# A change to a kernel

A Trainium2 kernel in Tile. Each change is traced through the code before it is run; then its result is given, and at the end why.

## The inputs

From the reference program:

~~~python
D_MODEL = 2048
BATCH = 1
SEQ = 256
DEPTH = 2
N_A_LAYERS = DEPTH // 2
N_B_LAYERS = DEPTH - N_A_LAYERS
SSD_EXPAND = 2
SSD_D_INNER = SSD_EXPAND * D_MODEL
SSD_HEAD_DIM = 64
SSD_N_HEADS = SSD_D_INNER // SSD_HEAD_DIM
SSD_N_GROUPS = 8
SSD_HEADS_PER_GROUP = SSD_N_HEADS // SSD_N_GROUPS
SSD_D_STATE = 128
SSD_CONV_W = 4
SSD_CHUNK = 256
SSD_BC_DIM = SSD_N_GROUPS * SSD_D_STATE
SSD_CONV_DIM = SSD_D_INNER + 2 * SSD_BC_DIM
SSD_IN_DIM = SSD_D_INNER + SSD_CONV_DIM + SSD_N_HEADS
DIL_PATTERNS = ((128, 1), (512, 4), (2048, 16))
DIL_N_GROUPS = len(DIL_PATTERNS)
DIL_HEADS = 8
DIL_HEAD_DIM = 128
DIL_Q_WIDTH = DIL_N_GROUPS * DIL_HEADS * DIL_HEAD_DIM
DIL_OUT_WIDTH = DIL_HEADS * DIL_HEAD_DIM
DIL_IN_DIM = DIL_Q_WIDTH + DIL_OUT_WIDTH
DIL_KV_DIM = 2 * DIL_Q_WIDTH
DIL_BLOCK = 128
DEEPNORM_ALPHA = (2 * DEPTH) ** 0.25
DEEPNORM_BETA = (8 * DEPTH) ** -0.25
LN_EPS = 1e-5
RMS_EPS = 1e-5
kernel_name = "hybrid_yoco_ssd_dilated_alibi_deepnorm"
def setup_inputs(seed: int = 0) -> dict:
    key = jax.random.key(seed)
    ks = jax.random.split(key, 20)
    f32 = jnp.float32
    nA, nB, D = N_A_LAYERS, N_B_LAYERS, D_MODEL
    nrm = lambda k, shp, sc: jax.random.normal(k, shp, f32) * sc
    dt0 = jnp.exp(jax.random.uniform(ks[8], (nA, SSD_N_HEADS), f32,
                                     np.log(1e-3), np.log(1e-1)))
    return {
        "x": nrm(ks[0], (BATCH, SEQ, D), 1.0),
        "c": nrm(ks[1], (BATCH, D), 1.0),
        "ada_w": nrm(ks[2], (DEPTH, D, 3 * D), 0.1 * D ** -0.5),
        "ada_b": nrm(ks[3], (DEPTH, 3 * D), 0.01),
        "ln_g": 1.0 + nrm(ks[4], (DEPTH, D), 0.01),
        "ln_b": nrm(ks[5], (DEPTH, D), 0.01),
        "a_in_w": nrm(ks[6], (nA, D, SSD_IN_DIM), D ** -0.5),
        "a_conv_w": nrm(ks[7], (nA, SSD_CONV_W, SSD_CONV_DIM), SSD_CONV_W ** -0.5),
        "a_conv_b": nrm(ks[9], (nA, SSD_CONV_DIM), 0.01),
        "a_dt_bias": dt0 + jnp.log(-jnp.expm1(-dt0)),
        "a_A_log": jnp.log(jax.random.uniform(ks[10], (nA, SSD_N_HEADS), f32, 1.0, 16.0)),
        "a_D": 1.0 + nrm(ks[11], (nA, SSD_N_HEADS), 0.01),
        "a_norm_g": 1.0 + nrm(ks[12], (nA, SSD_D_INNER), 0.01),
        "a_out_w": nrm(ks[13], (nA, SSD_D_INNER, D), DEEPNORM_BETA * SSD_D_INNER ** -0.5),
        "kv_w": nrm(ks[14], (D, DIL_KV_DIM), D ** -0.5),
        "b_in_w": nrm(ks[15], (nB, D, DIL_IN_DIM), D ** -0.5),
        "b_out_w": nrm(ks[16], (nB, DIL_OUT_WIDTH, D), DEEPNORM_BETA * DIL_OUT_WIDTH ** -0.5),
    }
def setup_inputs(seed=0):
    import zlib
    import numpy as np
    out = dict(_drawn_inputs(seed))
    spreads = {}
    factors = {'ada_b': 6.572, 'ln_g': 4.032, 'ln_b': 3.886, 'a_conv_b': 8.0, 'a_D': 8.0, 'a_norm_g': 8.0}
    for name, (base, spread) in spreads.items():
        noise = np.random.default_rng([zlib.crc32(name.encode()), seed]).standard_normal(out[name].shape)
        drawn = base * np.exp(spread * noise) if base else spread * noise
        out[name] = __import__('jax').numpy.asarray(drawn.astype(out[name].dtype))
    for name, factor in factors.items():
        out[name] = (out[name] * factor).astype(out[name].dtype)
    return out
~~~

## The kernel

This version passes the check below. Parts that the changes do not touch are left out, as marked.

~~~python
import heapq
import random
from contextlib import ExitStack
import numpy as np
import concourse.bass as bass
import concourse.tile as tile
from concourse import mybir
from concourse._compat import with_exitstack
F32 = mybir.dt.float32
F32R = mybir.dt.float32r
I32 = mybir.dt.int32
AF = mybir.ActivationFunctionType
# ... lines 13 to 15 left out
DRAM = bass.MemoryType.DRAM
P = 128
L = 256
D = 2048
KT = D // P
DI = 4096
G = 8
HPG = 8
NH = 64
# ... lines 25 to 38 left out
CI, CC, CB, CT, CM, NCONST = 0, 128, 144, 240, 368, 624
NKEY = 768
WSUB = [("bc", g) for g in (2, 4, 6)]
CD, CA, NBIAS = 0, NKEY, 2 * NKEY
# ... lines 43 to 47 left out
        self.tiles = tiles
# ... lines 49 to 52 left out
def trunk(ctx, tc, xT, x, ada0, crow, par, cst, bias, lnrow, ada, wdt, win, wsub, wout, wkv, wk, wbin, wbout, out):
    nc = tc.nc
    del PINS[:]
    V, S, T = nc.vector, nc.scalar, nc.tensor
    cons = ctx.enter_context(tc.tile_pool(name="cons", bufs=1))
    wp = ctx.enter_context(tc.tile_pool(name="wp", bufs=3))
    act = ctx.enter_context(tc.tile_pool(name="act", bufs=1))
    sm = ctx.enter_context(tc.tile_pool(name="sm", bufs=2))
    dr = ctx.enter_context(tc.tile_pool(name="dr", bufs=2, space=DRAM))
    mm = ctx.enter_context(tc.tile_pool(name="mm", bufs=4, space=PSUM))
    aux = None
    def bcast(dst, src, off=0):
        nc.sync.dma_start(dst, bass.AP(tensor=src.tensor, offset=src.offset + off,
                                       ap=[[0, P], [1, dst.shape[-1]]]))
    cb_ = cons.tile([P, D], F32, name="cb_")
# ... lines 68 to 71 left out
    def pv(name):
        a, b = OFF[name]
        return prm[:, a - NB:b - NB]
    ident = cc[:, CI:CI + 128]
# ... lines 76 to 84 left out
    def load_piece(src, n=1):
        raw = wp.tile([P, 1024], F32, name="raw", bufs=6)
        for c_ in parts(1024, n):
            m = nc.sync.dma_start(raw[:, c_], src[:, c_])
            note("half" if n > 1 else "piece", m)
        return raw
    def split(raw, into=None, n=1):
        hi, lo = into or [wp.tile([P, 1024], F32R, name=n_, bufs=4) for n_ in ("whi", "wlo")]
        for c_ in parts(1024, n):
            a = S.activation(hi[:, c_], raw[:, c_], AF.Copy)
            m = V.tensor_tensor(lo[:, c_], raw[:, c_], hi[:, c_].bitcast(F32), op=ALU.subtract)
            if n > 1:
                note("low", m)
                note("high", a)
        return hi.rearrange("p (k n) -> p k n", k=2), lo.rearrange("p (k n) -> p k n", k=2)
    def stir(to, n, after=None):
# ... lines 101 to 104 left out
    jobs = []
# ... lines 106 to 111 left out
    def cm_piece(src, q, ps, ahi, alo, k0=0, k1=KT, raw=None, n=1):
        hi, lo = split(load_piece(src[q]) if raw is None else raw, n=n)
        for k in range(2):
            kt = 2 * q + k
            for n in range(8):
                n, late = n % 4, n // 4
# ... lines 118 to 126 left out
    def cm_part(part, ps, w, k, kt, both, high, first):
        hi, lo = w
# ... lines 129 to 138 left out
    def cm_wide(src, both, high, rate=(0, 1), k0=0):
        ps = acc_pair()
        for q in range(k0 // 4, KT // 4):
# ... lines 142 to 145 left out
            background(*rate)
        return ps
    def join(ps, dst):
        for n in range(2):
            S.activation(dst[:, n, :], ps[n][:, 1, :], AF.Copy)
            V.tensor_tensor(dst[:, n, :], ps[n][:, 0, :], dst[:, n, :], op=ALU.add)
    def cm_join(src, dst, rate=(0, 1)):
        join(cm_wide(src, xp, xhi, rate), dst)
    def tiles(ps):
        return [ps[n // 2][:, n % 2, :] for n in range(4)]
    def tm_piece(src, q, ps, ahi, alo, k0=0, k1=KT, raw=None, n=1):
        tm_mults(q, split(load_piece(src[q]) if raw is None else raw, n=n), ps, ahi, alo, k0, k1, range(2))
    def tm_mults(q, w, ps, ahi, alo, k0, k1, blocks):
        hi, lo = w
        for k in range(2):
            kt = 2 * q + k
            for b in blocks:
                h_, l_ = ahi(kt)[:, b * P:b * P + P], alo(kt)[:, b * P:b * P + P]
                begin = T.matmul(ps[b], h_, hi[:, k, :], start=kt == k0, stop=False)
                T.matmul(ps[b], h_, lo[:, k, :], start=False, stop=False)
                end = T.matmul(ps[b], l_, hi[:, k, :], start=False, stop=kt == k1 - 1)
        recent[0] = begin
        return end
    def tm_pair():
        return [mm.tile([P, 512], F32, name="acc") for _ in range(2)]
    def tm_chunk(src, ahi, alo, nk=KT, rate=(0, 1), k0=0, pre=None, keep=()):
        ps = tm_pair()
        n = nk // 2 - len(keep)
        for q in range(k0 // 2, n):
            if pre:
                pre(q)
            tm_piece(src, q, ps, ahi, alo, k0, nk)
            background(*rate)
        held = [(q, split(load_piece(src[q]), into=into)) for q, into in zip(range(n, nk // 2), keep)]
        for b in range(2):
            for q, w in held:
                tm_mults(q, w, ps, ahi, alo, k0, nk, (b,))
        return ps
    def split_act(dst_hi, dst_lo, val, hi_engine=None):
        S.activation(dst_hi, val, AF.Copy)
        V.tensor_tensor(dst_lo, val, dst_hi.bitcast(F32), op=ALU.subtract)
    sm.tile([P, 84], F32, name="pad", bufs=1)
    magic = cons.tile([P, 2], I32, name="magic")
    V.memset(magic, 0x5F3759DF)
    def rsqrt(v, tag):
        y = sm.tile(list(v.shape), F32, name=tag + "y")
        sh = sm.tile(list(v.shape), I32, name=tag + "s")
        V.tensor_scalar(sh, v.bitcast(I32), 1, None, op0=ALU.logical_shift_right)
        V.tensor_tensor(y.bitcast(I32), magic[:, :v.shape[1]], sh, op=ALU.subtract)
        t = sm.tile(list(v.shape), F32, name=tag + "t")
        for _ in range(3):
            V.tensor_tensor(t, y, y, op=ALU.mult)
            V.scalar_tensor_tensor(t, t, -0.5, v, op0=ALU.mult, op1=ALU.mult)
            V.scalar_tensor_tensor(y, t, 1.5, y, op0=ALU.add, op1=ALU.mult)
        return y
    KIND = ("shift", "scale", "gate")
    mod = [cons.tile([P, KT, 3], F32, name=f"mod{i}") for i in range(2)]
    gated = [dr.tile([D], F32, name=f"gated{i}", bufs=1) for i in range(2)]
    adab = cc[:, CB:CT].rearrange("p (i k j) -> p i k j", i=2, j=3)
    def shift(i, kt):
        return mod[i][:, kt, 0:1]
    def scale(i, kt):
        return mod[i][:, kt, 1:2]
    def ada_load(pool, layer, kind, ct):
        raw = pool.tile([P, D], F32, name="araw", bufs=2)
        for c_ in ada_loads(layer, kind, ct):
            m = nc.sync.dma_start(raw[:, c_], ada[layer, KIND.index(kind), ct][:, c_])
            note((kind, ct, layer), m)
        return raw
    def ada_parts(layer, kind, ct):
        if layer or kind == "gate" or ct > 1:
            return [slice(0, D)]
        return [slice(768 * i, 768 * i + 768) for i in range(2)] if ct else [slice(0, 512), slice(512, 1024), slice(1024, 1280)]
    def ada_loads(layer, kind, ct):
        return [slice(0, 1024)] if layer == ct == 0 and kind != "gate" else ada_parts(layer, kind, ct)
    def ada_dot(layer, kind, ct, raw, first=None, rest=None):
        j = KIND.index(kind)
        to = mod[layer][:, ct, j:j + 1]
        cuts = ada_parts(layer, kind, ct)
        n = len(cuts)
        if n == 1:
            V.scalar_tensor_tensor(raw, raw, 1.0, cb_, op0=ALU.mult, op1=ALU.mult, accum_out=to)
            return
        sums = ada_sums(ct, n)
        for i, c_ in enumerate(cuts):
            part = rest[:, j] if ct == 0 and i == 2 else raw[:, c_]
            note(("dot", ct), V.scalar_tensor_tensor(part, part, 1.0, cb_[:, c_], op0=ALU.mult,
                                                     op1=ALU.mult, accum_out=sums[:, j, i:i + 1]))
        if kind == "shift":
            V.tensor_copy(sums[:, :, n], adab[:, 0, ct, 0:2])
            m = mod[0][:, ct, 0:2]
            note(("dot", ct), V.tensor_reduce(m, sums, axis=AX.X, op=ALU.add))
            note(("dot", ct), V.tensor_tensor(m, first[1 - ct][0][:, :, 0], m, op=ALU.add))
    def ada_sums(ct, n):
        return mod[ct][:, :2 * n + 2, 2].rearrange("p (j i) -> p j i", j=2)
# ... lines 241 to 253 stand in the diff
            raw = loaded.pop(0)
            if i + 1 < len(cols):
                loaded.append(ada_load(pool, *cols[i + 1]))
            ada_dot(*cols[i], raw)
        jobs.extend(lambda i=i: step(i) for i in range(len(cols)))
    def drain():
        while jobs:
            jobs.pop(0)()
    def high_low():
        t = [act.tile([P, KT // 2, 2, L], F32R, name=f"act{i}") for i in range(2)]
        return Halves(t), Halves([x[:, :, 0, :] for x in t]), Halves([x[:, :, 1, :] for x in t])
    hp, hhi, hlo = high_low()
    with ExitStack() as cA:
        pa = cA.enter_context(tc.tile_pool(name="pa", bufs=1))
        y = [pa.tile([P, 2, 512], F32, name=f"y{g}") for g in range(G)]
        def as_cm(t):
            return t.rearrange("p b n -> p (b n)").rearrange("p (i l) -> p i l", i=4)
        dtT = pa.tile([P, 2, NH], F32, name="dtT")
        vv = pa.tile([P, 128], F32, name="vv")
# ... lines 273 to 288 stand in the diff
                S.activation(acc, ps, AF.Identity, bias=pv("convb")[:, ct:ct + 1], scale=w[:, 3:4])
                for j in (2, 1, 0):
                    o = 3 - j
                    V.scalar_tensor_tensor(acc[:, o:], ps[:, :L - o], w[:, j:j + 1], acc[:, o:],
                                           op0=ALU.mult, op1=ALU.add)
                S.activation(dst, acc, AF.Silu)
            def bc_conv(g, t):
                for i in range(2):
# ... lines 297 to 322 stand in the diff
                return hlo[:, kt, :]
            def product(kind, g, pre=None):
                src, k0, part = begun.get((kind, g), (None, 0, None))
# ... lines 326 to 337 stand in the diff
                    if g not in sz:
                        sz[g] = p0.tile([P, 2, 512], F32, name="sz")
                    for b in range(2):
                        if part is not None:
                            V.tensor_tensor(part[:, b, :], ps[b], part[:, b, :], op=ALU.add)
                        S.activation(sz[g][:, b, :], part[:, b, :] if part is not None else ps[b], AF.Silu)
                    return
                t = []
                for w in range(2):
                    ps = cm_wide(wsub[2 * WSUB.index((kind, g)) + w], hp, hhi, rate=R, k0=k0)
                    for n in range(2):
                        if part is None:
                            t.append(p0.tile([P, L], F32, name="ct", bufs=4))
                            S.activation(t[-1], ps[n][:, 1, :], AF.Copy)
                            V.tensor_tensor(t[-1], ps[n][:, 0, :], t[-1], op=ALU.add)
                        else:
                            t.append(part[:, 2 * w + n, :])
                            for i in range(2):
                                V.tensor_tensor(t[-1], ps[n][:, i, :], t[-1], op=ALU.add)
                bc_conv(g, t)
            with ExitStack() as c0:
                pe = c0.enter_context(tc.tile_pool(name="pe", bufs=2))
                ex = c0.enter_context(tc.tile_pool(name="ex", bufs=4, space=PSUM))
                first = [acc_pair(ex), acc_pair(ex)]
                cols = [(0, kind, kt) for kt in range(KT) for kind in ("scale", "shift")]
                raws, xts, late = [], {}, []
# ... lines 364 to 371 left out
                def h_step():
                    _, kind, kt = cols[h_step.i]
                    raw = raws[h_step.i]
# ... lines 375 to 381 left out
                    if kind == "shift":
                        if kt > 1:
                            ada_bias(0, slice(kt, kt + 1), slice(0, 2))
                        t = pe.tile([P, L], F32, name="htmp")
                        if kt > 1:
                            S.activation(t, xts[kt // 2][:, kt % 2, :], AF.Identity, bias=shift(0, kt), scale=scale(0, kt))
                            S.activation(hhi[:, kt, :], t, AF.Copy)
                        else:
                            note("hhi", S.activation(hhi[:, kt, :], xts[0][:, kt, :], AF.Identity, bias=shift(0, kt), scale=scale(0, kt)))
                            note(("dot", kt), V.tensor_scalar(t, xts[0][:, kt, :], scale(0, kt), shift(0, kt), op0=ALU.mult, op1=ALU.add))
# ... lines 392 to 404 stand in the diff
                            n = -2 if sum(o[0] == -2 for o in order) == sum(o[0] == -1 for o in order) else -1
                            order.append((n, sum(o[0] == n for o in order), False))
                        else:
# ... lines 408 to 414 stand in the diff
                        k, q, _ = order[len(pieces)]
                        pieces.append(load_piece(source[k][q], 2 if len(pieces) < 4 else 1))
                flat = [t.rearrange("p b n -> p (b n)") for t in (y[6], y[7], szt[1])]
                cw = [[flat[0][:, i * L:i * L + L] for i in range(4)] + [flat[1][:, i * L:i * L + L] for i in (2, 3)],
                      [flat[2][:, i * L:i * L + L] for i in range(4)]]
                rest = flat[1][:, :512].rearrange("p (j n) -> p j n", j=2)
                note("first", nc.sync.dma_start(cc[:, :CT], cst[:, :CT]))
# ... lines 422 to 464 left out
                def dt_product(raw):
                    raw = raw.rearrange("p (k n) -> p k n", n=NH)
                    pd = mm.tile([P, 2, L], F32, name="acc")
                    w = [wp.tile([P, 1024], F32R, name=n_, bufs=4).rearrange("p (k j n) -> p k j n", j=2, n=NH) for n_ in ("whi", "wlo")]
                    for i in range(2):
                        hi, r = w[i][:, :, 0, :], raw[:, 8 * i:8 * i + 8, :]
# ... lines 471 to 474 left out
                    row = pe.tile([P, L + NH], F32, name="dtrow", bufs=1)
# ... lines 476 to 479 left out
                    pt = mm.tile([P, 2, L], F32, name="acc")[:, 0, :128]
# ... lines 481 to 484 left out
                for i, (k, q, ends) in enumerate(order):
                    fetch_piece()
                    if i == 16:
                        note("later", nc.sync.dma_start(prm, par[:, NB:]))
                    if i == 20:
                        note("later", nc.sync.dma_start(cc[:, CT:], cst[:, CT:]))
# ... lines 491 to 497 stand in the diff
                    k0, k1 = (begin[k], 2 * q + 2 if ends else KT) if k in part else (0, KT)
                    if z:
                        tm_piece(source[k], q, pss[k], hh_, hl_, k0=k0, k1=k1, raw=pieces[i], n=2 if i < 4 else 1)
                    else:
                        cm_piece(source[k], q, pss[k], hhi, hlo, k0=k0, k1=k1, raw=pieces[i], n=2 if i < 4 else 1)
                    if ends:
                        del begin[k]
                        for w in range(2):
                            place = part[k][1][:, w, :] if z else part[k][1][:, 2 * w:2 * w + 2, :]
                            if k in done:
                                V.tensor_tensor(place, pss[k][w], place, op=ALU.add)
                            else:
                                S.activation(place, pss[k][w], AF.Copy)
# ... lines 511 to 515 left out
                f, half, low, dots = noted["first"], noted["half"], noted["low"], noted[("dot", 1)]
# ... lines 517 to 521 left out
                PINS.append((dots1[0].ins.name, noted["product"][LATE]))
                dot = noted[("dot", 0)]
                line = dot[:2] + dot[3:5] + dot[2:3] + dot[5:] + low[0:4:2] + noted["hlo"][:1] + low[4:5] + dots[:2] + low[6:7] + dots[2:] + \
                    low[1:4:2] + noted["hlo"][1:2] + low[5::2]
                PINS.extend(zip(line[1:], line))
                high, hhis = noted["high"], noted["hhi"]
                PINS.extend([(hhis[0], high[0]), (high[2], hhis[0]), (hhis[1], high[1]), (high[3], hhis[1])] +
# ... lines 529 to 539 stand in the diff
            aT = aT.rearrange("p (b h) -> p b h", b=2)
            V.scalar_tensor_tensor(e, vv, -1.0, vv, op0=ALU.mult, op1=ALU.max)
            S.activation(e, e, AF.Exp, scale=-1.0)
            V.tensor_scalar(s_, e, 2.0, None, op0=ALU.add)
            V.reciprocal(s_, s_)
# ... lines 545 to 553 left out
            pc = aux.tile([P, 512], F32, name="aux")[:, :192].rearrange("p (b h) -> p b h", b=3)
# ... lines 555 to 561 left out
            pr = aux.tile([P, 512], F32, name="aux")[:64, :L]
# ... lines 563 to 566 left out
            def stage1(g):
                pcb = aux.tile([P, 512], F32, name="aux")[:, :384].rearrange("p (a n) -> p a n", a=3)
# ... lines 569 to 575 left out
                for w in range(2):
# ... lines 577 to 585 left out
                    S.activation(seg, seg, AF.Exp, scale=-1.0)
                    V.tensor_tensor(seg.rearrange("p h b n -> p h (b n)"), seg.rearrange("p h b n -> p h (b n)"),
                                    cb[:, 0:2, :].rearrange("p b n -> p (b n)")[:, None, :].to_broadcast([P, 4, L]),
                                    op=ALU.mult)
                    segs.append(seg)
# ... lines 591 to 604 stand in the diff
                ss = sm.tile([P, 2], F32, name="ss")
                po = aux.tile([P, 512], F32, name="aux")
                T.matmul(po, cb[:, 2, :], xo, start=True, stop=True)
                V.tensor_tensor(xo.rearrange("p (h e) -> p h e", h=HPG), po.rearrange("p (h e) -> p h e", h=HPG),
                                dec[:, 1, g * HPG:(g + 1) * HPG, None].to_broadcast([P, HPG, 64]), op=ALU.mult)
                V.tensor_tensor(y[g][:, 1, :], xo, y[g][:, 1, :], op=ALU.add)
                for b in range(2):
                    py = aux2.tile([P, 512], F32, name="py")
# ... lines 613 to 619 left out
                V.tensor_scalar(ms, ss, 1.0 / 512, EPS, op0=ALU.mult, op1=ALU.add)
                return rsqrt(ms, "a")
            def stage3(g, rs):
                for b in range(2):
                    S.activation(y[g][:, b, :], y[g][:, b, :], AF.Copy, scale=rs[:, b:b + 1])
            product("z", 0)
# ... lines 626 to 641 stand in the diff
                if q == 2:
                    stage3(G - 2, rs)
# ... lines 644 to 671 stand in the diff
        u = [pu.tile([P, D], F32, name=f"u{b}") for b in range(2)]
        st = [sm.tile([P, 4, 6], F32, name=f"st{b}", bufs=1) for b in range(2)]
        def residual(c, ps, b, gate_, xres, stats):
            V.tensor_tensor(gate_[1], ps, gate_[0], op=ALU.mult)
            V.scalar_tensor_tensor(u[b][:, c], xres, ALPHA, gate_[1], op0=ALU.mult, op1=ALU.add)
            for i, d in enumerate(stats):
# ... lines 678 to 683 left out
        def ln_scale(blocks=(0, 1), stats=None, shift_too=True):
# ... lines 685 to 701 left out
            return r, nb
        cols1 = [(1, kind, kt) for kt in range(KT) for kind in ("scale", "shift")] + \
                [(1, "gate", kt) for kt in range(KT)]
        for n in range(4):
            ps = tm_chunk(wout[n], lambda kt: yhi[kt // 16][:, kt % 16, :], lambda kt: ylo[kt // 4][:, kt % 4, :],
# ... lines 707 to 713 stand in the diff
            for b in range(2):
                xr = pn.tile([P, 512], F32, name="xr", bufs=2)
                nc.sync.dma_start(xr, x[b * P:b * P + P, c])
                residual(c, ps[b], b, (gt, u[b][:, c]), xr, [st[b][:, n, :]])
            if n == 2:
                root_ahead(2, 1)
        drain()
# ... lines 721 to 732 left out
        def x_tiles(kt, pool, name, blocks=(0, 1)):
            pt = aux.tile([P, 512], F32, name="aux")[:, :P * len(blocks)]
# ... lines 735 to 754 left out
    pb = ctx.enter_context(tc.tile_pool(name="pb", bufs=1, reuse_waits="tile"))
# ... lines 756 to 758 left out
    with ExitStack() as cL:
        pl = cL.enter_context(tc.tile_pool(name="pl", bufs=3, reuse_waits="tile"))
        R = (2, 5)
        blocks = [(wk[6 * hq + 2 * g + w], kk[hq][:, g, 2 * w:2 * w + 2, :])
# ... lines 763 to 767 left out
        def open_block(b):
# ... lines 769 to 772 left out
            for q in range(NOPEN // 2):
                if b == 0:
                    ws.append([split(load_piece(src[q])) for src, _ in values[:2]])
                for ps, (hi, lo) in zip(pss, ws[q]):
                    for k in range(4):
                        low, k = k // 2, k % 2
                        h_, l_ = (t[:, 2 * q + k, b * P:b * P + P] for t in (xhi, xlo))
# ... lines 780 to 784 left out
        pss, ws = [[], []], []
# ... lines 786 to 790 left out
        for q in range(NOPEN // 2, KT // 2):
            for i in range(NOPEN if q == NOPEN // 2 else 2 * q + 4, min(2 * q + 6, KT)):
                x_tiles(i, pl, "xtmp")
            for ps, (src, _) in zip(pss, values):
# ... lines 795 to 802 stand in the diff
            values_out(tm_chunk(src, hx, lx, rate=R), dst)
        drain()
        ada_bias(1, slice(0, KT), slice(0, 2))
        for kt in range(KT):
            t = pl.tile([P, L], F32, name="htmp")
            S.activation(t, xhi[:, kt, :].bitcast(F32), AF.Identity, bias=shift(1, kt), scale=scale(1, kt))
            V.scalar_tensor_tensor(t, xlo[:, kt, :].bitcast(F32), scale(1, kt), t, op0=ALU.mult, op1=ALU.add)
            split_act(xhi[:, kt, :], xlo[:, kt, :], t)
        for n in range(4):
            cs_ = slice(512 * n, 512 * n + 512)
            lnr = [pl.tile([P, 512], F32, name=f"lnr{i}", bufs=2) for i in range(2)]
            for i in range(2):
                bcast(lnr[i], lnrow, i * D + 512 * n)
            for b in range(2):
                V.tensor_tensor(u[b][:, cs_], u[b][:, cs_], lnr[0], op=ALU.mult)
                V.tensor_tensor(u[b][:, cs_], u[b][:, cs_], lnr[1], op=ALU.add)
    cQ = ctx.enter_context(ExitStack())
    pc2 = cQ.enter_context(tc.tile_pool(name="pc2", bufs=2))
    aux2 = ctx.enter_context(tc.tile_pool(name="aux3", bufs=2, space=PSUM))
    bs = cb_[:, :NBIAS]
# ... lines 823 to 833 stand in the diff
            h = 4 * hq + i
            bi = pc2.tile([P, NKEY], F32, name="bi", bufs=2)
            for g, c in ((1, slice(0, P)), (2, slice(P, 2 * P)), (0, slice(2 * P, NKEY))):
                V.scalar_tensor_tensor(bi[:, c], dmat[:, c], SLOPES[g * H + h], amask[:, c], op0=ALU.mult, op1=ALU.add)
            bi = bi.rearrange("p (a k) -> p a k", a=3)
            pT = pc2.tile([P, 2, 4, P], F32, name="pT", bufs=1)
            for b in range(2):
                cb = slice(b * P, b * P + P)
                pq = aux.tile([P, 512], F32, name="aux")
# ... lines 843 to 869 left out
    def z_gate(hq, qq):
        for w in range(2):
            z = qq[:, 1, 2 * w:2 * w + 2, :]
            cm_join(wbin[2 * (6 + hq) + w], z)
            S.activation(z, z, AF.Silu)
        V.tensor_tensor(qq[:, 0], qq[:, 0], qq[:, 1], op=ALU.mult)
    qs = [queries(0)]
# ... lines 877 to 882 stand in the diff
    oglo = pb.tile([P, H, L], F32R, name="vt0")
    for hq in range(2):
        c = slice(4 * hq, 4 * hq + 4)
        split_act(oghi[:, c, :], oglo[:, c, :], qs[hq][:, 0])
    gt, lnt = (act.tile([P, 2, D], F32, name=f"act{i}") for i in range(2))
    bcast(gt[:, 0, :], gated[1])
# ... lines 889 to 899 left out
        ps = tm_chunk(wbout[n], *og, nk=H)
# ... lines 901 to 903 left out
    spare = {"hi": pb.tile([P, 3, 1024], F32R, name="kk1"), "lo": pb.tile([P, 3, 1024], F32R, name="vt1")}
    held = []
    for i in range(8):
        into = [spare[h][:, i, :] if i < 3 else pf.tile([P, 1024], F32R, name=f"{h}{i}") for h in ("hi", "lo")] \
# ... lines 908 to 910 left out
    rows = wp.tile([P, 1024], F32, name="raw", bufs=6)[:, :512]
# ... lines 912 to 917 left out
    ps = [tm_pair() for _ in range(2)]
# ... lines 919 to 932 left out
    for i, w in enumerate((slice(0, 256), slice(256, 512))):
        c = slice(1536 + w.start, 1536 + w.stop)
        half = (mm.tile([P, 512], F32, name="acc") if i else ps[1][1])[:, :w.stop - w.start]
        for q in range(4):
            hi, lo = held[4 + q]
            last = tm_mults(q, (hi[:, :, w], lo[:, :, w]), {1: half}, *og, 0, H, (1,))
        residual(c, half, 1, (gt[:, 0, c], gt[:, 1, c]), u[1][:, c], [st8[:, 3 + i, :]])
    po = [(aux if c % 2 else aux2).tile([P, 512], F32, name="aux" if c % 2 else "po") for c in range(4)]
# ... lines 941 to 943 left out
    for po_, c in chunks[-1:] + chunks[:-1]:
        k, c = c.start // 512, slice(c.start % 512, c.start % 512 + c.stop - c.start)
        first = T.matmul(po_, pick[:, k, :], rhi[:, c], start=True, stop=False)
# ... lines 947 to 973 left out
    n = 1
    for _, c in list(a.ap)[1:]:
        n *= c
    return n
# ... lines 978 to 985 stand in the diff
        n = _n(ins[0])
        if "float32r" in str(ins[0].dtype):
            return (n / 2400 + 0.0133 if n < 512 else 0.2268), 0.177 + n / 2400, None, 0
        if x.is_transpose:
# ... lines 990 to 995 left out
    ps = any(str(a.bass_ap.tensor.space) == bass.MemoryType.PSUM for a in ins + [o])
# ... lines 997 to 1012 left out
    __slots__ = ("i", "e", "occ", "lat", "tab", "nb", "pred", "succ", "allocs", "frees", "due", "at", "end", "left", "ready", "key")
def graph(ins):
    nodes, tiles, live, lastpe = [], {}, {}, {}
    for x in ins:
# ... lines 1017 to 1023 stand in the diff
        for a, w in [(a, False) for a in _aps(x.ins)] + [(a, True) for a in _aps(x.outs)]:
            b = a.bass_ap
            t = b.tensor
            if not hasattr(t, "tag"):
                continue
# ... lines 1029 to 1031 left out
            if psum or str(t.space) == bass.MemoryType.DRAM:
                mask, p0, p1 = 1, 0, 1
            else:
# ... lines 1035 to 1047 left out
                mask, p0, p1 = _masks[key]
# ... lines 1049 to 1078 left out
def build(ins, pools):
    nodes, tiles = graph(ins)
    ordinal, bytag = {}, {}
    for t, (tag, rec, first) in tiles.items():
# ... lines 1083 to 1116 left out
def prepare(ins, pools, pins=()):
    nodes, tiles, bytag, ordinal, rng = build(ins, pools)
# ... lines 1119 to 1122 left out
    for tag, ts in bytag.items():
        if tag not in rng:
            continue
        a, b, bufs, full, part = rng[tag]
# ... lines 1127 to 1141 left out
    for t, (tag, rec, first) in tiles.items():
# ... lines 1143 to 1145 left out
        nodes[first].allocs = [q for q in nodes[first].allocs if tiles[q][0] in rng]
# ... lines 1147 to 1150 left out
def forward(P, key, hold, penalty=1.3):
    nodes, tiles, bytag, ordinal, rng = P
# ... lines 1153 to 1175 left out
    def release(i):
        v = nodes[i]
        if v.allocs:
            for t in v.allocs:
                waiting[tiles[t][0]][ordinal[t]] = i
# ... lines 1181 to 1202 left out
    def begin(i, t):
# ... lines 1204 to 1225 left out
        for j in v.succ:
            w = nodes[j]
            g = (t + (v.lat + 0.034 if w.pred[i] == 2 and v.e != "PE" else v.occ)) if (v.e == w.e and v.e != "SP") else t if not w.pred[i] else (fin[i] + (sem(w.e) if v.e and w.e else 0.0))
# ... lines 1229 to 1278 left out
    while True:
# ... lines 1280 to 1298 left out
        if e == "Activation" and a:
            k0, i0 = a[0]
            if nodes[i0].tab and nodes[i0].tab != table:
                alt = [(k, i) for k, i in a if not nodes[i].tab or nodes[i].tab == table]
                if alt and min(alt)[0] < k0 + penalty:
# ... lines 1304 to 1306 left out
                    k0, i0 = m
# ... lines 1308 to 1355 left out
def backward(P, start, fin, order, slotedge, T):
    nodes, tiles, bytag, ordinal, rng = P
# ... lines 1358 to 1409 left out
    first = [i for i in range(n) if cnt[i] == 0]
# ... lines 1411 to 1431 left out
    assert all(x is not None for x in r), sum(x is None for x in r)
# ... lines 1433 to 1437 left out
    P = prepare(ins, tc.info.pools, PINS)
# ... lines 1439 to 1463 left out
def _layout(x, c, ada_w, ada_b, ln_g, ln_b, a_in_w, a_conv_w, a_conv_b, a_dt_bias,
# ... lines 1465 to 1500 left out
    z, xs, bb, cc, dt = (w[:, a:b] for a, b in ((0, 4096), (4096, 8192), (8192, 9216), (9216, 10240), (10240, 10304)))
    bc = np.stack([bb.reshape(D, G, P), cc.reshape(D, G, P)], 2).reshape(D, 2048)
    win = _pieces(np.concatenate([bc, xs, z], 1))
# ... lines 1504 to 1529 left out
~~~

## The check

Each version is built for the chip and then run in the instruction-level simulator with its race detector on. The run must end, and the outputs must be finite and agree with the reference within bounds. A version can fail by a data race, a semaphore race, a deadlock, NaN or inf, wrong values, a read of memory that it has not written, or a refusal by the build. The simulator fills memory that was never written with NaN and refuses most reads of bytes that still belong to an earlier tile. Tile gives a tile its slot at its first write; tiles of one tag take their slots in the order in which the code first writes them, while other ready work may be reordered; a deadlock over slots is found when the kernel is built. The race detector takes semaphore waits and drains, with what follows from them, as order. Queue order serves between TensorE's matmuls and transposes, except in the row-tile case below; on another engine it does not order a compute instruction's write after an earlier compute instruction's read, whatever the distance. It also counts as data races, when nothing orders them, two engines on one PSUM bank and 32-partition quadrant, reads included; two matmuls from different row tiles of one tiling mode into one bank and quadrant; and two Pool instructions in which different Q7 cores both read or both write the same 16 partitions, the cores being counted from each operand's start partition. A wait on an engine's compute instruction covers its earlier compute instructions. Most reads of SBUF or PSUM bytes last written under another tensor's name are refused, padding included.

## Change 1, to the kernel above

~~~diff
--- before.py
+++ after.py
@@ -241,13 +241,13 @@
     def ada_bias(layer, kts, kinds):
         m = mod[layer][:, kts, kinds]
         V.tensor_tensor(m, m, adab[:, layer, kts, kinds], op=ALU.add)
-    def gate_out(layer):
-        ada_bias(layer, slice(0, KT), slice(2, 3))
-        pt = aux.tile([P, 512], F32, name="aux")[:KT, :P]
-        T.transpose(pt, mod[layer][:, :, 2], ident)
-        row = sm.tile([KT, P], F32, name="row", bufs=1)
+    def gate_out(layer, k0=0, k1=KT):
+        ada_bias(layer, slice(k0, k1), slice(2, 3))
+        pt = aux.tile([P, 512], F32, name="aux")[:k1 - k0, :P]
+        T.transpose(pt, mod[layer][:, k0:k1, 2], ident)
+        row = sm.tile([KT, P], F32, name="row", bufs=1)[:k1 - k0]
         V.tensor_copy(row, pt)
-        nc.sync.dma_start(gated[layer].rearrange("(k p) -> k p", p=P), row)
+        nc.sync.dma_start(gated[layer].rearrange("(k p) -> k p", p=P)[k0:k1], row)
     def queue(pool, cols):
         loaded = [ada_load(pool, *cols[0])]
         def step(i):
@@ -273,16 +273,31 @@
         cumT = pa.tile([P, 2, NH], F32, name="cumT")
         dec = pa.tile([P, 2, NH], F32, name="dec")
         cumd = dr.tile([64, L], F32, name="cumd", bufs=1)
+        back = [dr.tile([3 + L, 512], F32, name=f"back{i}", bufs=1) for i in range(2)]
+        def mod4(t):
+            return t.rearrange("p (r j) -> p r j", r=4)
+        def y_tiles(g):
+            for j in range(0, 4, 2):
+                pt = aux.tile([P, 512], F32, name="aux").rearrange("p (i l) -> p i l", i=2)
+                for i in range(2):
+                    for b in range(2):
+                        T.transpose(pt[:, i, b * P:b * P + P], y[g][:, b, (j + i) * P:(j + i) * P + P], ident)
+                for i in range(2):
+                    ct = 4 * g + j + i
+                    w, hi = pv("normg")[:, ct:ct + 1], mod4(yhi[g // 4][:, ct % 16, :])
+                    t = pt[:, i, :].rearrange("p (j r) -> p r j", r=4)
+                    S.activation(hi, t, AF.Copy, scale=w)
+                    V.scalar_tensor_tensor(mod4(ylo[g][:, j + i, :]), t, w, hi.bitcast(F32), op0=ALU.mult, op1=ALU.subtract)
         with ExitStack() as cS:
             wp1 = cS.enter_context(tc.tile_pool(name="wp1", bufs=2))
             p0 = cS.enter_context(tc.tile_pool(name="p0", bufs=2))
             szt = [p0.tile([P, 2, 512], F32, name="sz") for _ in range(2)]
             begun = {("z", 0): (win[12], 6, szt[0]), ("z", 1): (win[13], 4, szt[1]),
-                     ("xs", 1): (win[5], 4, y[1]), ("bc", 2): (win[1], 4, as_cm(y[2])),
+                     ("xs", 1): (win[5], 4, y[1]), ("bc", 2): (win[1], 4, as_cm(pa.tile([P, 2, 512], F32, name="spare"))),
                      ("z", 2): (win[14], 14, y[3]), ("bc", 4): (win[2], 12, as_cm(y[5])), ("z", 4): (win[16], 6, y[6]),
-                     ("z", 3): (win[15], 12, y[4]), ("z", 6): (win[18], 10, p0.tile([P, 2, 512], F32, name="z6", bufs=1)),
+                     ("z", 3): (win[15], 12, y[4]), ("xs", 2): (win[6], 10, y[2]),
                      ("z", 5): (win[17], 8, y[7])}
-            bc, sz = {}, dict(enumerate(szt))
+            xs, bc, sz = {}, {}, dict(enumerate(szt))
             def conv(ps, ct, dst):
                 w = pv("convw")[:, 4 * ct:4 * ct + 4]
                 acc = p0.tile([P, L], F32, name="cacc", bufs=3)
@@ -297,26 +312,34 @@
                     bc[g + i] = p0.tile([P, 2, L], F32, name="bcm", bufs=3)
                     conv(t[2 * i], 32 + g + i, bc[g + i][:, 0, :])
                     conv(t[2 * i + 1], 40 + g + i, bc[g + i][:, 1, :])
-            def xs_conv(g, ps):
-                w = p0.tile([P, 4, 512], F32, name="crow", bufs=1)
-                rows = crow.offset + g * 5 * 512
-                nc.sync.dma_start(w, bass.AP(tensor=crow.tensor, offset=rows, ap=[[0, P], [512, 4], [1, 512]]))
-                taps = []
+            def xs_conv(g, t):
+                xs[g] = p0.tile([P, 4, L], F32, name="xs", bufs=1)
+                for i in range(4):
+                    conv(t[i], 4 * g + i, xs[g][:, i, :])
+            def x_conv(g, ps, part):
+                x_, d = y[g], back[g % 2]
+                w = px.tile([P, 5, 512], F32, name="crow", bufs=1)
+                nc.sync.dma_start(w, bass.AP(tensor=crow.tensor, offset=crow.offset + g * 5 * 512,
+                                             ap=[[0, P], [512, 5], [1, 512]]))
                 for b in range(2):
-                    taps.append([p0.tile([P, 512], F32, name=f"tap{j}", bufs=2) for j in range(3)])
-                    for j in range(3):
-                        V.tensor_tensor(taps[b][j], ps[b], w[:, j, :], op=ALU.mult)
-                    V.tensor_tensor(y[g][:, b, :], ps[b], w[:, 3, :], op=ALU.mult)
-                def add(dst, src):
-                    nc.gpsimd.dma_start(dst, src, accum_op=ALU.add)
-                for b in range(2):
-                    for j in (2, 1, 0):
-                        o = 3 - j
-                        add(y[g][o:, b, :], taps[b][j][:P - o])
-                        if b:
-                            add(y[g][:o, b, :], taps[0][j][P - o:])
-                    add(y[g][:, b, :], bass.AP(tensor=crow.tensor, offset=rows + 4 * 512, ap=[[0, P], [1, 512]]))
-                S.activation(y[g], y[g], AF.Silu)
+                    if part is not None:
+                        V.tensor_tensor(x_[:, b, :], ps[b], x_[:, b, :], op=ALU.add)
+                    else:
+                        S.activation(x_[:, b, :], ps[b], AF.Copy)
+                def rows(o):
+                    return bass.AP(tensor=d.tensor, offset=d.offset + o * 512, ap=[[512, P], [P * 512, 2], [1, 512]])
+                def times(t, j):
+                    V.tensor_tensor(t, t, w[:, j:j + 1, :].to_broadcast([P, 2, 512]), op=ALU.mult)
+                nc.sync.dma_start(rows(3), x_)
+                moved = [px.tile([P, 2, 512], F32, name=f"moved{j}", bufs=1) for j in range(3)]
+                for j in (2, 1, 0):
+                    nc.sync.dma_start(moved[j], rows(j))
+                times(x_, 3)
+                V.tensor_tensor(x_, x_, w[:, 4:5, :].to_broadcast([P, 2, 512]), op=ALU.add)
+                for j in (2, 1, 0):
+                    times(moved[j], j)
+                    V.tensor_tensor(x_, x_, moved[j], op=ALU.add)
+                S.activation(x_, x_, AF.Silu)
             def hh_(kt):
                 return hhi[:, kt, :]
             def hl_(kt):
@@ -326,12 +349,7 @@
                 if src is None:
                     src = win[{"bc": g // 2, "xs": 4 + g, "z": 12 + g}[kind]]
                 if kind == "xs":
-                    ps = tm_chunk(src, hh_, hl_, rate=R, k0=k0)
-                    if part is not None:
-                        for b in range(2):
-                            V.tensor_tensor(part[:, b, :], ps[b], part[:, b, :], op=ALU.add)
-                        ps = [part[:, b, :] for b in range(2)]
-                    xs_conv(g, ps)
+                    x_conv(g, tm_chunk(src, hh_, hl_, rate=R, k0=k0), part)
                     return
                 if kind == "z":
                     ps = tm_chunk(src, hh_, hl_, rate=R, k0=k0, pre=pre)
@@ -392,13 +410,13 @@
                         late.append(lambda: note("hlo", V.tensor_tensor(hlo[:, kt, :], t, hhi[:, kt, :].bitcast(F32),
                                                                         op=ALU.subtract)))
                 h_step.i = 0
-                names = "z0 z1 x1 b2 z2 b4 z4 z3 z6 z5".split()
+                names = "z0 z1 x1 b2 z2 b4 z4 z3 x2 z5".split()
                 part = {n: p[1:] for n, p in zip(names, begun.values())}
                 two = "h"
                 order = []
                 for row in ("b4:0. z3:0. h h z1:0. z0:0. z2:0. b2:0 x1:0", "b2:1. x1:1. z1:1. z4:0 z4:1 h h",
-                            "z4:2. z0:1 z0:2. z5:0 h h", "z5:1 z5:2 z5:3. z6:0 z6:1 h h",
-                            "z6:2 z6:3 z6:4. b4:1 b4:2 h h", "b4:3 b4:4 b4:5. z3:1 z3:2 h h",
+                            "z4:2. z0:1 z0:2. z5:0 h h", "z5:1 z5:2 z5:3. x2:0 x2:1 h h",
+                            "x2:2 x2:3 x2:4. b4:1 b4:2 h h", "b4:3 b4:4 b4:5. z3:1 z3:2 h h",
                             "z3:3 z3:4 z3:5. z2:1 z2:2 h h", "h h z2:3 z2:4 z2:5 z2:6."):
                     for w in row.split():
                         if w == two:
@@ -408,7 +426,7 @@
                             order.append((w[:2], int(w[3]), w[-1] == "."))
                 order[-5:-5] = [("dt", 0, False)]
                 source = {"dt": wdt, -2: win[0], -1: win[4], **{n: p[0] for n, p in zip(names, begun.values())}}
-                pss = {-2: first[0], -1: [t.rearrange("p a l -> p (a l)") for t in first[1]]}
+                pss = {-2: first[0], -1: first[1]}
                 pieces = []
                 def fetch_piece():
                     if len(pieces) < len(order):
@@ -491,7 +509,7 @@
                     if k == "dt":
                         dt_product(pieces[i])
                         continue
-                    z = k == -1 or str(k)[0] in "zx"
+                    z = str(k)[0] in "zx"
                     if k in part and k not in begin:
                         begin[k] = 2 * q
                         pss[k] = tm_pair() if z else acc_pair()
@@ -529,11 +547,15 @@
                             [(m, hhis[0]) for m in noted["cb"][3:]])
                 PINS.extend((m, noted["hlo"][4], 0) for m in noted["later"])
                 bc_conv(0, tiles(first[0]))
-                xs_conv(0, pss[-1])
+                xs_conv(0, tiles(first[1]))
             aux = cS.enter_context(tc.tile_pool(name="aux", bufs=2, space=PSUM, reuse_waits="tile"))
             aux2 = cS.enter_context(tc.tile_pool(name="aux2", bufs=2, space=PSUM, reuse_waits="tile"))
             px = pe = cS.enter_context(tc.tile_pool(name="px", bufs=2, reuse_waits="tile"))
-            R = (1, 5)
+            R = (1, 8)
+            none = px.tile([P, 512], F32, name="xo", bufs=1)
+            V.memset(none[:3], 0.0)
+            for d in back:
+                nc.sync.dma_start(d[:3, :], none[:3])
             scratch = wp1.tile([P, D], F32, name="araw")
             e, s_, q_, aT = (scratch[:, 128 * i:128 * i + 128] for i in range(4))
             ea, cumr = scratch[:, 512:576], scratch[:64, 768:1024]
@@ -591,14 +613,19 @@
                 xd = px.tile([P, 2, 512], F32, name="xd", bufs=1)
                 xo = px.tile([P, 512], F32, name="xo", bufs=1)
                 of = slice(g * HPG, (g + 1) * HPG)
+                def by_head(to, of_, factor):
+                    V.tensor_tensor(to.rearrange("p (h e) -> p h e", h=HPG), of_.rearrange("p (h e) -> p h e", h=HPG),
+                                    factor[:, :, None].to_broadcast([P, HPG, 64]), op=ALU.mult)
                 for b in range(2):
-                    heads = y[g][:, b, :].rearrange("p (h e) -> p h e", h=HPG)
+                    x_ = y[g][:, b, :]
+                    if g == 0:
+                        x_ = aux.tile([P, 512], F32, name="aux")
+                        for i in range(4):
+                            T.transpose(x_[:, i * P:i * P + P], xs[g][:, i, b * P:b * P + P], ident)
                     if b == 0:
-                        V.tensor_tensor(xo.rearrange("p (h e) -> p h e", h=HPG), heads,
-                                        dec[:, 0, of, None].to_broadcast([P, HPG, 64]), op=ALU.mult)
-                    V.tensor_tensor(xd[:, b, :].rearrange("p (h e) -> p h e", h=HPG), heads,
-                                    dtT[:, b, of, None].to_broadcast([P, HPG, 64]), op=ALU.mult)
-                    V.tensor_tensor(heads, heads, dskip[:, of, None].to_broadcast([P, HPG, 64]), op=ALU.mult)
+                        by_head(xo, x_, dec[:, 0, of])
+                    by_head(xd[:, b, :], x_, dtT[:, b, of])
+                    by_head(y[g][:, b, :], x_, dskip[:, of])
                 return segs, xd, cb, xo
             dskip = pv("dsk")
             def stage2(g, segs, xd, cb, xo):
@@ -626,16 +653,18 @@
             rs = None
             for g in range(G - 1):
                 if g == 1:
-                    queue(wp1, [(0, "gate", kt) for kt in range(KT)])
-                    jobs.append(lambda: gate_out(0))
+                    queue(wp1, [(0, "gate", kt) for kt in range(KT // 2)])
+                    jobs.append(lambda: gate_out(0, 0, KT // 2))
+                if g == 6:
+                    drain()
                 if g % 2 == 1:
                     product("bc", g + 1)
-                product("xs", g + 1)
+                product(*(("xs", g + 1) if g < G - 2 else ("z", G - 2)))
                 if rs is not None:
                     stage3(g - 1, rs)
                 st1 = stage1(g)
                 if g < G - 2:
-                    product("z", g + 1)
+                    product(*(("z", g + 1) if g < G - 3 else ("xs", G - 1)))
                 rs = stage2(g, *st1)
             st1 = []
             def last_scores(q):
@@ -644,28 +673,14 @@
                     st1.extend(stage1(G - 1))
             product("z", G - 1, last_scores)
             drain()
+            yhi = [act.tile([P, KT, L], F32R, name=f"act{i}") for i in range(2)]
+            ylo = {0: pa.tile([P, 4, L], F32R, name="spare")}
+            y_tiles(0)
             stage3(G - 1, stage2(G - 1, *st1))
         aux = ctx.enter_context(tc.tile_pool(name="auxb", bufs=2, space=PSUM, reuse_waits="tile"))
         pn = cA.enter_context(tc.tile_pool(name="pn", bufs=1, reuse_waits="tile"))
-        yhi = [act.tile([P, KT, L], F32R, name=f"act{i}") for i in range(2)]
-        ylo = {g: pn.tile([P, 4, L], F32R, name=f"ylo{g}") for g in (0, 1, 2, 3, 4, 7, 5, 6)}
-        def mod4(t):
-            return t.rearrange("p (r j) -> p r j", r=4)
-        def y_tiles(g):
-            for j in range(0, 4, 2):
-                pt = aux.tile([P, 512], F32, name="aux").rearrange("p (i l) -> p i l", i=2)
-                for i in range(2):
-                    for b in range(2):
-                        T.transpose(pt[:, i, b * P:b * P + P], y[g][:, b, (j + i) * P:(j + i) * P + P], ident)
-                for i in range(2):
-                    ct = 4 * g + j + i
-                    w, hi = pv("normg")[:, ct:ct + 1], mod4(yhi[g // 4][:, ct % 16, :])
-                    t = pt[:, i, :].rearrange("p (j r) -> p r j", r=4)
-                    S.activation(hi, t, AF.Copy, scale=w)
-                    V.scalar_tensor_tensor(mod4(ylo[g][:, j + i, :]), t, w, hi.bitcast(F32), op0=ALU.mult, op1=ALU.subtract)
+        ylo.update((g, pn.tile([P, 4, L], F32R, name=f"ylo{g}")) for g in (1, 2, 3, 4, 7, 5, 6))
         def y_ahead(q):
-            if q == 0:
-                y_tiles(0)
             if q % 2 == 0 and q // 2 + 1 < G:
                 y_tiles(q // 2 + 1)
         pu = ctx.enter_context(tc.tile_pool(name="pu", bufs=1, side="right"))
@@ -707,7 +722,9 @@
                           nk=2 * KT, rate=(1, 3) if n else (0, 1), pre=None if n else y_ahead,
                           keep=[[pa.tile([P, 1024], F32R, name=f"y{2 * i + j}") for j in range(2)] for i in range(HELD)] if n == 3 else ())
             if n == 0:
-                queue(pn, cols1[:16])
+                queue(pn, [(0, "gate", kt) for kt in range(KT // 2, KT)])
+                jobs.append(lambda: gate_out(0, KT // 2))
+                queue(pn, cols1[:8])
             gt = pn.tile([P, 512], F32, name="gt")
             bcast(gt, gated[0], 512 * n)
             c = slice(512 * n, 512 * n + 512)
@@ -795,8 +812,7 @@
                 tm_piece(src, q, ps, hx, lx)
         for ps, (_, dst) in zip(pss, values):
             values_out(ps, dst)
-        queue(pl, cols1[16:])
-        jobs.append(lambda: gate_out(1))
+        queue(pl, cols1[8:2 * KT])
         for src, dst in blocks:
             cm_join(src, dst, rate=R)
         for src, dst in values[2:]:
@@ -823,11 +839,14 @@
     nc.sync.dma_start(bs, bias)
     dmat, amask = bs[:, CD:CD + NKEY], bs[:, CA:CA + NKEY]
     R = (0, 1)
+    queue(pc2, cols1[2 * KT:])
+    jobs.append(lambda: gate_out(1))
+    R = (1, 3)
     def queries(hq):
         qq = pc2.tile([P, 12, L], F32, name="qq").rearrange("p (g i) l -> p g i l", g=NG)
         for g in range(NG):
             for w in range(2):
-                cm_join(wbin[2 * (2 * g + hq) + w], qq[:, g, 2 * w:2 * w + 2, :])
+                cm_join(wbin[2 * (2 * g + hq) + w], qq[:, g, 2 * w:2 * w + 2, :], rate=R)
         return qq
     def attend(hq, qq):
         for i in range(4):
@@ -877,6 +896,7 @@
     attend(0, qs[0])
     qs.append(queries(1))
     attend(1, qs[1])
+    drain()
     for hq in range(2):
         z_gate(hq, qs[hq])
     oghi = pb.tile([P, H, L], F32R, name="kk0")
@@ -978,8 +998,6 @@
 def price(x, e):
     outs, ins = _aps(x.outs), _aps(x.ins)
     o = outs[0]
-    if e == "Pool" and "DMA" in type(x).__name__:
-        return 1.0, 3.2, None, 0
     if e == "SP":
         return 0.36, 3.0 if str(o.bass_ap.tensor.space) == bass.MemoryType.DRAM and hasattr(o.bass_ap.tensor, "tag") else 0.0, None, _n(o) * list(o.ap)[0][1] * 4
     if e == "PE":
@@ -1017,7 +1035,7 @@
         if type(x).__name__ == "BassTilePoolBoundary":
             continue
         v = Node()
-        v.i, v.e = len(nodes), str(x.engine).split(".")[1]
+        v.i, v.e = len(nodes), "SP" if "DMA" in type(x).__name__ else str(x.engine).split(".")[1]
         v.occ, v.lat, v.tab, v.nb = price(x, v.e)
         v.pred, v.succ, v.allocs, v.frees = {}, [], [], []
         nodes.append(v)
~~~

### Trace

1. Hunks in order.
- `gate_out` takes `k0,k1`; touches `mod[layer]`, tag `aux`, `row`, a slice of `gated[layer]`.
- `back`, two DRAM tiles [259,512]; `mod4`/`y_tiles` move up; `begun` drops `z6`, adds `("xs",2)` in `y[2]`, and puts `("bc",2)` in pa tag `spare`.
- `xs_conv` becomes channel-major for g=0; `x_conv` shifts rows through `back`, replacing Pool accumulate DMAs.
- `product` calls `x_conv`.
- `names`, the rows, `pss[-1]` and `z` follow.
- `xs_conv(0, tiles(first[1]))`; `R=(1,8)`; `none` zeroes `back[:3]`.
- `stage1` takes g=0 from PSUM transposes.
- The g loop reorders products and queues 8 gates; a `drain()` is added at g==6.
- `yhi`, `ylo[0]`, `y_tiles(0)` come before the last stage2.
- `queue(pn, ...)` holds gates 8..15, then `cols1[:8]`.
- `queue(pl, cols1[8:2*KT])`.
- `queue(pc2, cols1[2*KT:])` with `gate_out(1)` after the load into `bs`; `queries` gets a rate; `drain()` after `attend(1)`.
- The price model treats all DMAs as SP.

2. `gate_out(0,0,8)`: `mod[0][:, 0:8, 2]` is [128,8], `pt` is [8,128], and `row[:8]` goes to `gated[0]` rows 0..7, elements 0..1023. All start at partition 0. The second call takes rows 8..15 and also starts `pt` and `row` at partition 0. Shapes agree.

3. `back`: `rows(3)` writes element (3+128b+p)*512, rows 3..258 of 259, in bounds. `rows(j)` reads row t+j, which holds x[t+j-3]; times tap j this is the `o = 3 - j` of `conv`. Rows 0..2 come from `none[:3]`, memset and stored before the first `x_conv` in program order. Does anything order the store before the `moved` loads? All go through one DRAM tile `d.tensor`, as `bcast` does with `gated`, and Tile makes its semaphore waits from tile access history. `times(x_, 3)` writes what the store reads, in the same history. The bias is `w[:, 4:5, :]`. `none` shares tag `xo` (bufs=1); its two readers do not depend on a later `xo`. This closes.

4. g=0: `str(-1)[0]` is "-", so piece -1 runs `cm_piece` into `first[1]`, an `acc_pair` like `first[0]`. `tiles` gives four channel blocks and `conv` uses ct 0..3, the indices before 32 (B) and 40 (C). `xs[0]` is [channel, 4, L]; `stage1` transposes [128,128] blocks into one [P,512] PSUM tile, then `by_head` reads it on VectorE with one PSUM input, which is legal. `y[0]` gets its first write there, by `dskip`, before stage2 reads it.

5. Borrowed tiles, by product order. g=0: xs1, z1. g=1: bc2, xs2, z2 (frees `y[3]`). g=2: xs3, z3 (frees `y[4]`). g=3: bc4 (frees `y[5]`), xs4, z4 (frees `y[6]`). g=4: xs5, z5 (frees `y[7]`). g=5: bc6, xs6, xs7. g=6: z6. Then z7. Each borrowed y is consumed before its own `x_conv`. x2 has pieces 0..4 and k0=10, so 2*5 = 10 agrees.

6. `y_tiles(0)`: `yhi` takes `act0`/`act1` after product z7, the last reader of h in the code. Stage3(0) has already run, at g=1. `ylo[0]` takes `spare` (4 KiB both times) after bc2's use. `y_ahead` at q=0 makes g=1. The closure finds `aux` open. Nothing is missing.

7. Gates 8..15: `queue(pn, gates)` loads gate 8, and the second queue at once loads `cols1[0]`. With `araw` bufs=2, gate 9's load then needs a slot. Is that a deadlock? Gate 8's `ada_dot` needs only its own load and `cb_`, so it frees the slot; gates go through one slot until the ninth job. No cycle. n=0 and n=1 read elements 0..1023, written earlier. n=2 needs gate_out, job nine. The body of `background` is left out; read as one job per three calls, chunks n=1 and n=2 make 32 calls and job nine falls on call 27, in time.

8. Layer 1 gates. What does `ada_dot` read? A one-part kind runs `V.scalar_tensor_tensor(raw, raw, 1.0, cb_, op0=ALU.mult, op1=ALU.mult, accum_out=to)`: raw weights times all 2048 columns of `cb_`, the broadcast conditioning vector. Before the new queue stand
`bs = cb_[:, :NBIAS]`
`nc.sync.dma_start(bs, bias)`
with NBIAS = 2*NKEY = 1536. So `cb_` columns 0..1535 hold `dmat` and `amask` from here on. The next printed lines are `dmat, amask = ...`, `R = (0, 1)`, then `queue(pc2, cols1[2 * KT:])`; no reload lies between.

9. Could the dots still see the old vector? They are traced after the DMA, from `background` calls in `queries` or from `drain()`. Tile orders them after that write as read-after-write on `cb_`, so the new bytes are seen on every schedule. First job: (1,gate,0) sums 1536 products with distances and mask values and only 512 with the conditioning vector. The middle and last jobs, kt=8 and kt=15, do the same. Before the change these columns ran from `queue(pl, cols1[16:])` and were done before `bs` was loaded.

10. Effect: `gate_out(1)` adds `adab` and stores the sums in `gated[1]`; `bcast(gt[:, 0, :], gated[1])` feeds `residual`, which multiplies the attention branch. All 2048 gate values of the last layer are wrong. The bytes were written under the name `cb_`, so no read is refused, and the order is tracked, so there is no race. Finiteness depends on the mask constant, whose line is left out.

11. Remaining places. pc2 gains `araw`, 2*8 KiB, after pl closed; the total cannot be formed. The SP pricing only moves the scheduler's costs, since every printed DMA now issues from `nc.sync`.

12. Ranking: the overwritten `cb_` is certain on every schedule and leaves tracked, written, wrong operands. A mask large enough to overflow, or a space refusal at pc2, is only possible. The version is expected to build, run to the end and give finite outputs that differ from the reference through the layer 1 gate.

Verdict before the run: it gives wrong values (chance of passing: 4 in 100).

### Result

The version produced NaN or inf.

~~~text
NonfiniteError: st0_4900 has 1024 nonfinite elements, 33.33333333333333%
~~~

## Trying a fix

Steps 8 to 10 found it: layer 1 gates dot weights with `bias` bytes in `cb_`. A large mask constant likely makes `gated[1]` huge. `st0` [128,4,6] holds 3072 elements; finite means with two overflowed variance terms in each of four chunks give 128*4*2 = 1024.

~~~diff
--- before.py
+++ after.py
@@ -837,5 +837,4 @@
     aux2 = ctx.enter_context(tc.tile_pool(name="aux3", bufs=2, space=PSUM))
     bs = cb_[:, :NBIAS]
-    nc.sync.dma_start(bs, bias)
     dmat, amask = bs[:, CD:CD + NKEY], bs[:, CA:CA + NKEY]
     R = (0, 1)
@@ -894,8 +893,9 @@
         V.tensor_tensor(qq[:, 0], qq[:, 0], qq[:, 1], op=ALU.mult)
     qs = [queries(0)]
+    drain()
+    nc.sync.dma_start(bs, bias)
     attend(0, qs[0])
     qs.append(queries(1))
     attend(1, qs[1])
-    drain()
     for hq in range(2):
         z_gate(hq, qs[hq])
~~~

All layer 1 gate dots and `gate_out(1)` are now traced during `queries(0)` or in the drain behind it, before `bias` overwrites `cb_`. Tile orders that load after their reads, and `attend(0)` after the load. No tile is added, so space totals stay. The remaining risks are a different fault behind the 1024 elements, or a wrong value in the new convolution path that the nonfinite stop hid. Chance of passing: 85 in 100.

The patched version passed the check.

The run confirms that dots traced before the `bias` load cure the fault; nothing was run on a chip. It does not test how the 1024 elements split: `st0` in layer 1, the size of the mask constant and two overflows per chunk rest on left-out lines, and four in two chunks also make 1024. Given up is the load's place ahead of `queries(0)`. Queueing in `pl` would also serve, but undoes the move.

## Why change 1 failed

The rule comes from the code: the same bytes of one tile cannot hold the bias while a later job still reads the vector there. Tile orders the accesses as they are traced, and does not bring back the old contents. Before the change, the last dot of `queue(pl, cols1[16:])` had been traced, at the latest by the `drain()` that followed, before `bs` was loaded.

A chip would be harmed too (not run): the overwrite is ordered, and the dots would take the wrong operand there as well.

The trace in hindsight. Steps 8 and 9 found the real cause. Step 12 chose the wrong symptom: it ranked "A mask large enough to overflow" as "only possible" and forecast finite outputs. Step 10 had left finiteness open, to a constant that is not printed.

Neither step followed the gate past `residual` into its `stats` argument. The printed code shows `amask` as the addend in the bias tile `bi` of `attend`, so large entries were to be expected. It also shows `st` tiles of shape `[P, 4, 6]` and a loop over `stats` right after `u` is written; the loop's body is left out, but if it takes squared deviations of `u`, a value need only exceed roughly 1e19 for its square to leave fp32. The exact constant is not printed, but overflow should have ranked above finite wrong values.

Step 7's count holds on its reading of `background`: job nine falls by call 27 of 32, and the patched version leaves those lines as they were. The run showed no second fault.

To carry over. When a job queue is moved to a later place, check that every tile its jobs read still holds the old contents there. If a mask replaces an operand, follow the sums into squared statistics before choosing finite wrong values over inf.
